# Re-timing the gate-projection fills around the mixer phase: fill schedule, the first evacuation beside the phase barrier, and the order of the sync queue's first loads

A Trainium2 kernel in raw Bass, reviewed for correctness before it was run.

## The reference

~~~python
import jax, jax.numpy as jnp
from jax import lax
import numpy as np
D_MODEL = 1024
BATCH = 1
SEQ = 1024
DEPTH = 1
MEM_LEN = 256
RW_HEADS = 8
RW_HEAD_DIM = 64
RW_WIDTH = RW_HEADS * RW_HEAD_DIM
DECAY_LORA = 64
AAA_LORA = 64
GATE_LORA = 128
RW_COLS = 3 * RW_WIDTH + DECAY_LORA + AAA_LORA + GATE_LORA
GN_EPS = 64e-5
ML_HEADS = 4
ML_HEAD_DIM = 128
ML_WIDTH = ML_HEADS * ML_HEAD_DIM
ML_CONV = 4
ML_CHUNK = 64
ML_COLS = 4 * ML_WIDTH + 2 * ML_HEADS
ML_NORM_EPS = 1e-6
IN_COLS = RW_COLS + ML_COLS + 2 * D_MODEL
D_FF = 2816
FFN_HALF = 0.5
XA_HEADS = 4
XA_HEAD_DIM = D_MODEL // XA_HEADS
NORM_EPS = 1e-5
kernel_name = "hybrid_rwkv7_mlstm_macaron_memxattn"
def _split(z, sizes):
    idx = np.cumsum(sizes)[:-1].tolist()
    return jnp.split(z, idx, axis=-1)
def _shift(u, j):
    if j == 0:
        return u
    return jnp.pad(u[:, :-j], ((0, 0), (j, 0), (0, 0)))
def _rmsnorm(x, g):
    xf = x.astype(jnp.float32)
    r = xf * lax.rsqrt(jnp.mean(xf * xf, axis=-1, keepdims=True) + NORM_EPS)
    return (r * g.astype(jnp.float32)).astype(x.dtype)
def _swiglu(h, w_gate, w_up, w_down):
    return (jax.nn.silu(h @ w_gate) * (h @ w_up)) @ w_down
def _causal_conv(u, w, b):
    out = b
    for j in range(ML_CONV):
        out = out + w[j] * _shift(u, j)
    return out
def _rwkv7_scan(r, decay, k, v, kk, kka):
    bsz, _, nh, n = r.shape
    def step(state, xs):
        r_t, w_t, k_t, v_t, kk_t, b_t = xs
        sa = jnp.einsum('bhvk,bhk->bhv', state, -kk_t)
        state = (state * w_t[:, :, None, :] + sa[..., None] * b_t[:, :, None, :]
                 + v_t[..., None] * k_t[:, :, None, :])
        return state, jnp.einsum('bhvk,bhk->bhv', state, r_t)
    xs = tuple(jnp.moveaxis(t, 1, 0) for t in (r, decay, k, v, kk, kka))
    init = jnp.zeros((bsz, nh, n, n), jnp.float32)
    _, y = lax.scan(step, init, xs)
    return jnp.moveaxis(y, 0, 1)
def _mlstm_chunkwise(q, k, v, i_pre, f_pre):
    bsz, seq, nh, dk = q.shape
    dv = v.shape[-1]
    nc, cl = seq // ML_CHUNK, ML_CHUNK
    def chunks(t):
        t = t.astype(jnp.float32).reshape((bsz, nc, cl, nh) + t.shape[3:])
        return jnp.moveaxis(t, 3, 1)
    q = chunks(q) * (dk ** -0.5)
    k, v = chunks(k), chunks(v)
    ig = chunks(i_pre)
    b = jnp.cumsum(jax.nn.log_sigmoid(chunks(f_pre)), axis=-1)
    b_end = b[..., -1]
    log_w_end = b_end[..., None] - b + ig
    m_chunk = jnp.max(log_w_end, axis=-1)
    w_end = jnp.exp(log_w_end - m_chunk[..., None])
    c_chunk = jnp.einsum('bhcl,bhclv,bhclk->bhcvk', w_end, v, k)
    n_chunk = jnp.einsum('bhcl,bhclk->bhck', w_end, k)
    def step(carry, xs):
        c, n, m = carry
        be, mc, cc, nck = xs
        m_new = jnp.maximum(be + m, mc)
        dec = jnp.exp(be + m - m_new)
        sc = jnp.exp(mc - m_new)
        c_new = dec[..., None, None] * c + sc[..., None, None] * cc
        n_new = dec[..., None] * n + sc[..., None] * nck
        return (c_new, n_new, m_new), (c, n, m)
    init = (jnp.zeros((bsz, nh, dv, dk), jnp.float32),
            jnp.zeros((bsz, nh, dk), jnp.float32),
            jnp.zeros((bsz, nh), jnp.float32))
    xs = tuple(jnp.moveaxis(t, 2, 0) for t in (b_end, m_chunk, c_chunk, n_chunk))
    _, (c_prev, n_prev, m_prev) = lax.scan(step, init, xs)
    c_prev = jnp.moveaxis(c_prev, 0, 2)
    n_prev = jnp.moveaxis(n_prev, 0, 2)
    m_prev = jnp.moveaxis(m_prev, 0, 2)
    causal = jnp.tril(jnp.ones((cl, cl), dtype=bool))
    log_d = jnp.where(causal, b[..., :, None] - b[..., None, :] + ig[..., None, :], -jnp.inf)
    log_inter = b + m_prev[..., None]
    m_row = jnp.maximum(log_inter, jnp.max(log_d, axis=-1))
    p = jnp.exp(log_d - m_row[..., None]) * jnp.einsum('bhcsk,bhcrk->bhcsr', q, k)
    w_inter = jnp.exp(log_inter - m_row)
    num = (jnp.einsum('bhcsr,bhcrv->bhcsv', p, v)
           + w_inter[..., None] * jnp.einsum('bhcvk,bhcsk->bhcsv', c_prev, q))
    den = jnp.sum(p, axis=-1) + w_inter * jnp.einsum('bhck,bhcsk->bhcs', n_prev, q)
    h = num / jnp.maximum(jnp.abs(den), jnp.exp(-m_row))[..., None]
    return jnp.moveaxis(h, 1, 3).reshape(bsz, seq, nh, dv)
def _token_mix(h, w_in, rw_mu, rw_w0, rw_w2, rw_a0, rw_a2, rw_g2, rw_k_k, rw_k_a, rw_r_k,
               rw_gn_w, rw_gn_b, ml_conv_w, ml_conv_b, ml_i_b, ml_f_b, ml_norm,
               w_up_rw, w_up_ml, w_out):
    bsz, seq, _ = h.shape
    f32 = jnp.float32
    z = h @ w_in
    z_rw, z_ml, z_gate = _split(z, [RW_COLS, ML_COLS, 2 * D_MODEL])
    z_rw = z_rw + (_shift(z_rw, 1) - z_rw) * rw_mu
    r, k, v, w_d, a_d, g_d = _split(z_rw, [RW_WIDTH] * 3 + [DECAY_LORA, AAA_LORA, GATE_LORA])
    w_raw = (rw_w0 + jnp.tanh(w_d) @ rw_w2).astype(f32)
    decay = jnp.exp(-jnp.exp(-jax.nn.softplus(-w_raw) - 0.5))
    a = jax.nn.sigmoid((rw_a0 + a_d @ rw_a2).astype(f32))
    g = (jax.nn.sigmoid(g_d) @ rw_g2).astype(f32)
    def heads(t):
        return t.astype(f32).reshape(bsz, seq, RW_HEADS, RW_HEAD_DIM)
    kf = k.astype(f32)
    kk = heads(kf * rw_k_k)
    kk = kk / jnp.maximum(jnp.linalg.norm(kk, axis=-1, keepdims=True), 1e-12)
    k_mod = heads(kf * (1.0 + (a - 1.0) * rw_k_a))
    r_h, v_h, a_h, w_h = heads(r), heads(v), heads(a), heads(decay)
    y = _rwkv7_scan(r_h, w_h, k_mod, v_h, kk, kk * a_h)
    mu = jnp.mean(y, axis=-1, keepdims=True)
    var = jnp.mean(jnp.square(y - mu), axis=-1, keepdims=True)
    gn_w = rw_gn_w.astype(f32).reshape(RW_HEADS, RW_HEAD_DIM)
    gn_b = rw_gn_b.astype(f32).reshape(RW_HEADS, RW_HEAD_DIM)
    y = (y - mu) * lax.rsqrt(var + GN_EPS) * gn_w + gn_b
    y = y + jnp.sum(r_h * k_mod * rw_r_k, axis=-1, keepdims=True) * v_h
    y_rw = y.reshape(bsz, seq, RW_WIDTH) * g
    q2, k2, v2, o2, i_pre, f_pre = _split(z_ml, [ML_WIDTH] * 4 + [ML_HEADS] * 2)
    qk = jax.nn.silu(_causal_conv(jnp.concatenate([q2, k2], axis=-1), ml_conv_w, ml_conv_b))
    q2, k2 = _split(qk, [ML_WIDTH, ML_WIDTH])
    def mh(t):
        return t.reshape(bsz, seq, ML_HEADS, ML_HEAD_DIM)
    hm = _mlstm_chunkwise(mh(q2), mh(k2), mh(v2), i_pre + ml_i_b, f_pre + ml_f_b)
    mu = jnp.mean(hm, axis=-1, keepdims=True)
    var = jnp.mean(jnp.square(hm - mu), axis=-1, keepdims=True)
    hm = ((hm - mu) * lax.rsqrt(var + ML_NORM_EPS)).reshape(bsz, seq, ML_WIDTH)
    y_ml = hm * ml_norm.astype(f32) * jax.nn.sigmoid(o2.astype(f32))
    g_a, g_b = _split(z_gate, [D_MODEL, D_MODEL])
    dt = h.dtype
    merged = (jax.nn.sigmoid(g_a) * (y_rw.astype(dt) @ w_up_rw)
              + jax.nn.sigmoid(g_b) * (y_ml.astype(dt) @ w_up_ml))
    return merged @ w_out
def _memory_attention(hq, hm, wq, wkv, wo):
    bsz, seq, _ = hq.shape
    mlen = hm.shape[1]
    q = (hq @ wq).reshape(bsz, seq, XA_HEADS, XA_HEAD_DIM)
    k, v = _split(hm @ wkv, [D_MODEL, D_MODEL])
    k = k.reshape(bsz, mlen, XA_HEADS, XA_HEAD_DIM)
    v = v.reshape(bsz, mlen, XA_HEADS, XA_HEAD_DIM)
    s = jnp.einsum('bshd,bmhd->bhsm', q, k).astype(jnp.float32) * (XA_HEAD_DIM ** -0.5)
    p = jax.nn.softmax(s, axis=-1).astype(hq.dtype)
    o = jnp.einsum('bhsm,bmhd->bshd', p, v).reshape(bsz, seq, D_MODEL)
    return o @ wo
def setup_inputs(seed: int = 0) -> dict:
    key = jax.random.key(seed)
    ks = iter(jax.random.split(key, 64))
    d = D_MODEL
    def nrm(shape, scale):
        return jax.random.normal(next(ks), (DEPTH,) + shape, jnp.float32) * scale
    def gain(shape):
        return 1.0 + 0.05 * jax.random.normal(next(ks), (DEPTH,) + shape, jnp.float32)
    def unif(shape, lo, hi):
        return jax.random.uniform(next(ks), (DEPTH,) + shape, jnp.float32, lo, hi)
    return {
        "x": jax.random.normal(next(ks), (BATCH, SEQ, d), jnp.float32),
        "mem": jax.random.normal(next(ks), (BATCH, MEM_LEN, d), jnp.float32),
        "ffn1_norm": gain((d,)),
        "ffn1_w_gate": nrm((d, D_FF), d ** -0.5),
        "ffn1_w_up": nrm((d, D_FF), d ** -0.5),
        "ffn1_w_down": nrm((D_FF, d), D_FF ** -0.5),
        "mix_norm": gain((d,)),
        "w_in": nrm((d, IN_COLS), d ** -0.5),
        "rw_mu": unif((RW_COLS,), 0.0, 1.0),
        "rw_w0": unif((RW_WIDTH,), -4.0, 1.0),
        "rw_w2": nrm((DECAY_LORA, RW_WIDTH), 0.5 * DECAY_LORA ** -0.5),
        "rw_a0": nrm((RW_WIDTH,), 0.1),
        "rw_a2": nrm((AAA_LORA, RW_WIDTH), AAA_LORA ** -0.5),
        "rw_g2": nrm((GATE_LORA, RW_WIDTH), GATE_LORA ** -0.5),
        "rw_k_k": 0.85 + nrm((RW_WIDTH,), 0.05),
        "rw_k_a": gain((RW_WIDTH,)),
        "rw_r_k": nrm((RW_HEADS, RW_HEAD_DIM), 0.1),
        "rw_gn_w": gain((RW_WIDTH,)),
        "rw_gn_b": nrm((RW_WIDTH,), 0.01),
        "ml_conv_w": nrm((ML_CONV, 2 * ML_WIDTH), ML_CONV ** -0.5),
        "ml_conv_b": nrm((2 * ML_WIDTH,), 0.01),
        "ml_i_b": unif((ML_HEADS,), -2.0, 0.0),
        "ml_f_b": unif((ML_HEADS,), 3.0, 6.0),
        "ml_norm": gain((ML_WIDTH,)),
        "w_up_rw": nrm((RW_WIDTH, d), RW_WIDTH ** -0.5),
        "w_up_ml": nrm((ML_WIDTH, d), ML_WIDTH ** -0.5),
        "w_out": nrm((d, d), d ** -0.5),
        "xa_norm": gain((d,)),
        "mem_norm": gain((d,)),
        "xa_wq": nrm((d, d), d ** -0.5),
        "xa_wkv": nrm((d, 2 * d), d ** -0.5),
        "xa_wo": nrm((d, d), d ** -0.5),
        "ffn2_norm": gain((d,)),
        "ffn2_w_gate": nrm((d, D_FF), d ** -0.5),
        "ffn2_w_up": nrm((d, D_FF), d ** -0.5),
        "ffn2_w_down": nrm((D_FF, d), D_FF ** -0.5),
        "final_norm": 1.0 + 0.05 * jax.random.normal(next(ks), (d,), jnp.float32),
    }
def reference(x, mem, ffn1_norm, ffn1_w_gate, ffn1_w_up, ffn1_w_down, mix_norm, w_in,
              rw_mu, rw_w0, rw_w2, rw_a0, rw_a2, rw_g2, rw_k_k, rw_k_a, rw_r_k, rw_gn_w, rw_gn_b,
              ml_conv_w, ml_conv_b, ml_i_b, ml_f_b, ml_norm, w_up_rw, w_up_ml, w_out,
              xa_norm, mem_norm, xa_wq, xa_wkv, xa_wo,
              ffn2_norm, ffn2_w_gate, ffn2_w_up, ffn2_w_down, final_norm):
    for l in range(DEPTH):
        x = x + FFN_HALF * _swiglu(_rmsnorm(x, ffn1_norm[l]), ffn1_w_gate[l], ffn1_w_up[l], ffn1_w_down[l])
        x = x + _token_mix(_rmsnorm(x, mix_norm[l]), w_in[l], rw_mu[l], rw_w0[l], rw_w2[l], rw_a0[l],
                           rw_a2[l], rw_g2[l], rw_k_k[l], rw_k_a[l], rw_r_k[l], rw_gn_w[l], rw_gn_b[l],
                           ml_conv_w[l], ml_conv_b[l], ml_i_b[l], ml_f_b[l], ml_norm[l],
                           w_up_rw[l], w_up_ml[l], w_out[l])
        x = x + _memory_attention(_rmsnorm(x, xa_norm[l]), _rmsnorm(mem, mem_norm[l]),
                                  xa_wq[l], xa_wkv[l], xa_wo[l])
        x = x + FFN_HALF * _swiglu(_rmsnorm(x, ffn2_norm[l]), ffn2_w_gate[l], ffn2_w_up[l], ffn2_w_down[l])
    return _rmsnorm(x, final_norm)
_drawn_inputs = setup_inputs
def setup_inputs(seed=0):
    import zlib
    import numpy as np
    out = dict(_drawn_inputs(seed))
    spreads = {}
    factors = {'rw_w2': 5.193,
     'rw_a0': 5.178,
     'rw_k_k': 8.0,
     'rw_k_a': 4.004,
     'rw_gn_w': 4.241,
     'rw_gn_b': 8.0,
     'ml_conv_b': 8.0,
     'ml_i_b': 8.0,
     'ml_norm': 4.173,
     'xa_norm': 8.0,
     'mem_norm': 7.798,
     'ffn2_norm': 2.974}
    for name, (base, spread) in spreads.items():
        noise = np.random.default_rng([zlib.crc32(name.encode()), seed]).standard_normal(out[name].shape)
        drawn = base * np.exp(spread * noise) if base else spread * noise
        out[name] = __import__('jax').numpy.asarray(drawn.astype(out[name].dtype))
    for name, factor in factors.items():
        out[name] = (out[name] * factor).astype(out[name].dtype)
    return out
~~~

## The kernel before

This version passed the check below.

Parts that the change does not touch are left out, as marked.

~~~python
from contextlib import ExitStack, nullcontext
import numpy as np
import concourse.bass as bass
from concourse import mybir
P = 128
D = 1024
T = 1024
KD = D // P
HALF = 512
NHALF = T // HALF
MEM = 256
FF = 2816
FFC = FF // P
FF_PARTS = (8, 8, 6)
SEG = 128
NSEG = T // SEG
NH = 8
HD = 64
RC = 4
MH = 4
XH = 4
RW_UNITS = 14
ML_UNITS = 16
GATES = 2 * KD
FILLS = GATES * NHALF
FILL_AT = (5, 8, 11, 14, 16, 19, 22, 25, 28)
PLAIN = 2
HROWS = 2 * KD + 1
LEVELS = 7
SMALL = 4
DEC = SEG + 1
EPS = 1e-5
GN_EPS = 64e-5
ML_EPS = 1e-6
KAPPA = float(np.exp(-0.5)) / 2
ML_SCALE = P ** -0.5
XA_SCALE = (D // XH) ** -0.5
ALU = mybir.AluOpType
ACT = mybir.ActivationFunctionType
F32 = mybir.dt.float32
F32R = mybir.dt.float32r
U32 = mybir.dt.uint32
AX_X = mybir.AxisListType.X
C_ID, C_ONES, C_HONES, C_LOW, C_UP, C_UPEQ, C_LEV = (n * P for n in range(7))
C_ADD = C_LEV + LEVELS * P
C_RST = C_ADD + P
C_SEL = C_RST + RC * DEC
C_RSC = C_SEL + MH * P
NCONST = C_RSC + 1
CONSTS = 2
VECS = [("ffn1_norm", 8), ("mix_norm", 8), ("xa_norm", 8), ("mem_norm", 8), ("ffn2_norm", 8), ("final_norm", 8),
        ("rw_mu", 14), ("rw_w0", 4), ("rw_a0", 4), ("rw_k_k", 4), ("rw_k_a", 4), ("rw_r_k", 4), ("rw_gn_w", 4),
        ("rw_gn_b", 4), ("conv_w0", 8), ("conv_w1", 8), ("conv_w2", 8), ("conv_w3", 8), ("conv_b", 8),
        ("ml_norm", 4)]
VCOL = {}
NVEC = 0
# ... lines 57 to 59 left out
class Steps:
    def __init__(self, sem, names):
        self.sem, self.names, self.n = sem, names, len(names)
        self.where = {name: k + 1 for k, name in enumerate(names)}
        self.next = 0
        assert len(self.where) == self.n
    def sig(self, name):
        assert self.names[self.next % self.n] == name, (name, self.names[self.next % self.n])
# ... lines 68 to 71 left out
L_PE, L_ACT, L_POOL = ["lora"], ["th", "ad", "tw", "ta", "gt"], ["kkr", "sq"]
F_PE = (["ss", "bonus", "aT", "vT", "bT", "kT", "A", "Mu", "am0T", "B", "W1", "E1", "Mv"]
        + [x for n in range(2, LEVELS) for x in ((f"W{n}", f"V{n - 1}", f"E{n}") if n - 1 > SMALL else (f"W{n}", f"E{n}"))]
        + ["F", f"V{LEVELS - 1}", "UQ", "Wst", "Z", "gate"])
F_ACT = (["P", "Pi", "lnn", "rinv", "atok", "vtok", "btok", "ktok", "Wc1"]
         + [x for n in range(2, LEVELS) for x in (f"Wc{n}", f"Tc{n - 1}")] + [f"Tc{LEVELS - 1}", "W1c", "Zc", "gev"])
F_DVE = (["dec", "scan", "hend", "cc", "gs", "av", "gu", "kmod", "ssc", "n1", "n2", "rin", "kk", "kka",
          "alpha", "beta", "bv", "pend", "A", "am0", "Mu", "U0", "B", "U1", "T1", "S0s", "Mv"]
         + [x for n in range(2, LEVELS) for x in ((f"U{n}", f"T{n}") if n <= SMALL else (f"U{n}",))] + ["Q", "Uf"])
F_POOL = ["rk", "rkb", "kap", "rho", "T0"] + [f"am{n}" for n in range(1, LEVELS)] + ["IU"]
B_PE = ["U", "Y", "dS", "mean", "var"]
B_ACT = ["Un", "Y0", "Y1", "lnv", "rsv"]
B_DVE = ["dS", "S", "yc", "ve", "g1", "g2", "g3", "y1"]
B_POOL = ["bvb", "ysq", "y2", "y3", "y4"]
M_PE = ["kT", "vT", "S", "den", "num", "mean", "var", "dC", "dN"]
M_ACT = ["gtok", "ktok", "E", "nm", "vtok", "D", "aden", "lnv", "rsv"]
M_DVE = ["arg", "P", "qe", "dmax", "rec0", "rec", "hm", "yc", "ve", "g1", "g2", "g3", "y1", "C", "N"]
M_POOL = ["kw", "dec", "ysq", "y2", "y3"]
XP_PE, XP_ACT, XP_DVE = ["S"], ["q", "e"], ["mx", "nmx", "r", "p"]
XO_PE, XO_ACT, XO_DVE = ["T", "O"], ["pt", "hi"], ["lo"]
ROWS_SEQ, ROWS_ACT, FINAL_SEQ = 11, 2, 52
def layer_kernel(nc, a, out):
    ctx = ExitStack()
    sems = {}
    def sem(name):
        if name not in sems:
            sems[name] = ctx.enter_context(nc.semaphore(name))
        return sems[name]
    def dram(name, shape):
        return nc.dram_tensor(name, shape, F32, kind="Internal").ap()
    x_park = dram("x_park", [P, KD, T])
    zrw_d = dram("zrw_d", [RW_UNITS, P, T])
    zml_d = dram("zml_d", [ML_UNITS, P, T])
    gates_d = dram("gates_d", [2, KD, P, T])
    gw_d = dram("gw_d", [GATES, P, 2 * KD * P])
    h_d = dram("h_d", [NHALF, P, HROWS * HALF])
    rows_d = dram("rows_d", [3, MH, T])
# ... lines 109 to 142 left out
    ROW = 4 * T
# ... lines 144 to 172 left out
    AL = mix("AL", (P, 2, NH, SEG), F32R)
# ... lines 174 to 179 left out
    ynw = ysq
    zm = mix("zm", (P, ML_UNITS, SEG))
    gtok = mix("gtok", (P, MH))
    gtoks = nc.alloc_sbuf_tensor_at("gtoks", [P, NSEG * MH], F32, offset=(base + 4 * C_SEL + 31) // 32 * 32)
# ... lines 184 to 186 left out
    CN = mix("CN", (P, 2, MH, SEG))
# ... lines 188 to 212 left out
    KB = 1024
# ... lines 214 to 228 left out
    G = [nc.alloc_psum_tensor(f"G{n}", [P, NHALF, HALF], F32) for n in range(4)]
# ... lines 230 to 279 left out
    bc_in = sem("bc_in")
    zo_in = sem("zo_in")
    rows_made = sem("rows_made")
    gtoks_pe, gtoks_made = sem("gtoks_pe"), sem("gtoks_made")
# ... lines 284 to 309 left out
    ACT_STEPS = (nsq_act, nh_act, mh_act, mg_act, l_act, f_act, b_act, m_act, xp_act, xo_act)
    DVE_STEPS = (nsq_dve, nh_dve, mh_dve, rp_dve, cv_dve, mg_dve, f_dve, b_dve, m_dve, xp_dve, xo_dve)
    PE_STEPS = (l_pe, f_pe, b_pe, m_pe, xp_pe, xo_pe)
    POOL_STEPS = (l_pool, f_pool, b_pool, m_pool)
    MIX_FREE, MIX_READY, MIX_DONE = 1, 2, 3
# ... lines 315 to 325 left out
    def runs():
        u = 0
        for names, n, tiles, first in stream:
            yield names, n, tiles, first, u
            u += n * len(names)
    staged = {("rw_in", PLAIN): 0, ("ml_in", 2 * MH): RW_UNITS - PLAIN}
    assert RW_UNITS - PLAIN + MH == GATES
    gates_u = gates_d.rearrange("n k p t -> (n k) p t")
    block = ctx.enter_context(nc.Block())
    class Count:
# ... lines 336 to 338 left out
        def advance(self, unit=0, act=0, dve=0, a=0, z=0, norm=0, norms=0):
# ... lines 340 to 345 left out
            self.norms += norms
    def barrier(eng, c):
        arrive(eng, c)
        meet(eng, c)
    def arrive(eng, c):
        c.phase += 1
        eng.drain().then_inc(phase_end, 1)
    def meet(eng, c):
        eng.wait_ge(phase_end, 3 * c.phase)
    def segment_fills(i):
        return range(FILL_AT[i], FILL_AT[i + 1])
    def loop(eng, n):
        return eng.Fori(0, n) if n > 1 else nullcontext(0)
# ... lines 359 to 375 left out
    def _(sp):
        def segment(ap, i):
            return ap.rearrange("u p t -> p u t")[:, :, bass.ds(i * SEG, SEG)]
        def decays(i):
# ... lines 380 to 382 left out
        def gate_weights(f):
            k = f % 2
            sp.dma_start(gw[:, k].rearrange("p s c -> p (s c)").bitcast(F32), gw_d[f % GATES]).then_inc(gw_in[k], 16)
        def tokens_part(q):
            rows = slice(q * HROWS // MH, (q + 1) * HROWS // MH)
            cols = slice(rows.start * HALF, rows.stop * HALF)
            sp.dma_start(hq[:, rows, :].rearrange("p n t -> p (n t)").bitcast(F32), h_d[0][:, cols]).then_inc(hq_part[q], 16)
        def tokens(h):
            sp.dma_start(hq[:].rearrange("p n t -> p (n t)").bitcast(F32), h_d[h]).then_inc(hq_in, 16)
        def fill_weights(f):
            sp.wait_ge(fill_made, f + 1)
            if f + 2 < FILLS:
                gate_weights(f + 2)
        def fill_store(f):
            sp.wait_ge(ev_made, f + 2)
            if f + 1 == GATES:
                tokens(1)
            h = f // GATES
            sp.dma_start(gates_u[f % GATES][:, h * HALF:(h + 1) * HALF], ev[:, f % 2]).then_inc(ev_out[f % 2], 16)
        def segment_io(i):
            more = i < NSEG - 1
            for f in segment_fills(i):
                fill_weights(f)
                fill_store(f)
                if f == FILL_AT[i] and more:
                    sp.wait_ge(*f_dve.at("Mu", i))
                    sp.dma_start(zs[:], segment(zrw_d, i + 1)).then_inc(zs_in, 16)
                    sp.wait_ge(*m_dve.at("qe", i))
                    sp.dma_start(zm[:, 0:3 * MH], segment(zml_d[0:3 * MH], i + 1)).then_inc(zm_in, 16)
            sp.wait_ge(*m_pool.at("y3", i))
            sp.dma_start(segment(y_d[0:RC], i), myo[:]).then_inc(ym_out, 16)
            if more:
                decays(i + 1)
                sp.dma_start(zm[:, 3 * MH:], segment(zml_d[3 * MH:], i + 1)).then_inc(zo_in, 16)
        def mixers_io():
            for k in range(2):
                sp.wait_ge(gw_out[k], (GATES // 2 + 1) * 16)
                gate_weights(k)
            sp.wait_ge(phase_end, 3 * MIX_FREE)
            sp.dma_start(zs[:], segment(zrw_d, 0)).then_inc(zs_in, 16)
            for f in range(2):
                fill_weights(f)
            sp.wait_ge(rows_out, 3 * 16)
            decays(0)
            for r in range(2):
                sp.wait_ge(z_out[r], (RW_UNITS // 2 + 2 * MH + 1) * 16)
            sp.dma_start(zm[:, 0:3 * MH], segment(zml_d[0:3 * MH], 0)).then_inc(zm_in, 16)
            sp.dma_start(zm[:, 3 * MH:], segment(zml_d[3 * MH:], 0)).then_inc(zo_in, 16)
            for f in range(FILL_AT[0]):
                if f >= 2:
                    fill_weights(f)
                fill_store(f)
            for i in range(NSEG):
                segment_io(i)
            for f in range(FILL_AT[NSEG], FILLS - 2):
                fill_weights(f)
                fill_store(f)
            sp.wait_ge(phase_end, 3 * MIX_DONE)
        for k in range(2):
            sp.sem_inc(gw_out[k], 16)
            sp.sem_inc(ev_out[k], 16)
        for names, n, tiles, first, u0 in runs():
            w, m = tiles * P, len(names)
            def load(k, name, idx, u):
                sp.wait_ge(split_made, u + (credit - 1))
                sp.dma_start(raw[:, k, 0:w], a[name][idx]).then_inc(raw_in[k], 16)
            def store_split(k, g):
                sp.wait_ge(gate_split, g * 2 + 6)
                sp.dma_start(gw_d[g], gw[:, k].rearrange("p s c -> p (s c)").bitcast(F32)).then_inc(gw_out[k], 16)
            if names == ["up"]:
                mixers_io()
            if names == ["ml_in"] and first == 3 * MH:
                sp.wait_ge(h_out, (2 * NHALF + 1) * 16)
                for u in range(n):
                    load((u0 + u) % 2, names[0], first + u, u0 + u)
                    tokens_part(u)
                continue
            if names == ["wkv"]:
                for u in range(2):
                    load((u0 + u) % 2, "wkv", u, u0 + u)
                sp.wait_ge(unit_used, u0 + credit)
                for u in range(2, n):
                    sp.dma_start(rawkv[:, u - 2, :], a["wkv"][u]).then_inc(kv_in[u - 2], 16)
# ... lines 466 to 468 left out
            def body(i, peeled):
                for r in range(rounds):
# ... lines 471 to 473 left out
                    if stage is not None:
                        g = i * rounds + (r + stage)
                        if peeled and r == 0:
                            sp.wait_ge(nrm_made, 1)
                            sp.wait_ge(store, KD * 16)
                        sp.wait_ge(gate_split, g * 2 + 2)
                        sp.dma_start(graw[:, r], a["gates_in"][g]).then_inc(graw_in[r], 16)
                        if not (peeled and r == 0):
                            store_split(1 - r, g - 1)
            if stage == 0 or names == ["up"]:
# ... lines 484 to 492 left out
            if stage:
                store_split(1, GATES - 1)
    @block.gpsimd
    def _(pool):
# ... lines 497 to 509 left out
        def iteration(i, front, back, more=True):
            F, B, M = f_pool, b_pool, m_pool
# ... lines 512 to 520 left out
            if back:
                tt(bvb[:], bv[:], vbc("rw_gn_b", SEG), ALU.add).then_inc(*B.sig("bvb"))
            if front:
                pool.wait_ge(*f_dve.at("kmod", i))
                tt(rkb[:], zs[:, 0:4, :], kmod[:], ALU.mult).then_inc(*F.sig("rk"))
# ... lines 526 to 531 left out
            if back:
                pool.wait_ge(*b_dve.at("yc", j))
                tt(ysq[:], Ys[:], Ys[:], ALU.mult).then_inc(*B.sig("ysq"))
            if not front:
                output()
                return
# ... lines 538 to 542 left out
            for n in range(1, LEVELS):
# ... lines 544 to 547 left out
                tt(AL[:, n % 2], Am[:], copies(C_LEV + n * P), ALU.mult).then_inc(*F.sig(f"am{n}"))
                if n == 3 and back:
                    output()
                if n == 4:
# ... lines 552 to 563 left out
            pool.wait_ge(ym_out, i * 16 + 16)
            pool.wait_ge(zo_in, i * 16 + 16)
            tt(myo[:], hm[:], zm[:, 12:16, :], ALU.mult).then_inc(*M.sig("y3"))
        nc.gpsimd.memset(zero[:], 0.0).then_inc(zero_made, 1)
        pool.wait_ge(zero_made, 1)
        aside = 0
        for names, n, tiles, first, u0 in runs():
            w, total = tiles * P, n * len(names)
            if names == ["wkv"]:
                aside = len(kv_in) // 2
                pool.wait_ge(split_made, u0 + n + credit)
                continue
# ... lines 576 to 601 left out
    def _(pe):
# ... lines 603 to 611 left out
        def product(bank, k, tiles, hi, lo, chunk_ready=None):
            if chunk_ready:
                for n, t in enumerate(tiles):
                    chunk_ready(t)
                    for h in range(NHALF):
                        cols = slice(h * HALF, (h + 1) * HALF)
                        last = tile3(bank[:, h, :], k, t, hi[:, n, cols], lo[:, n, cols], n == 0, n == len(tiles) - 1)
                return last
            for h in range(NHALF):
                cols = slice(h * HALF, (h + 1) * HALF)
                for n, t in enumerate(tiles):
                    last = tile3(bank[:, h, :], k, t, hi[:, n, cols], lo[:, n, cols], n == 0, n == len(tiles) - 1)
            return last
        def unit_ready(u):
# ... lines 626 to 638 left out
        def gemm(n, by, tiles=8, hi=hhi, lo=hlo, chunk_ready=None, after_first=None):
            count = c.act if by == "act" else c.dve
            def body(i, first):
                for r in range(min(n, 2)):
# ... lines 643 to 645 left out
                    product(bank, (c.unit + r) % 2, range(tiles), hi, lo,
                            chunk_ready if first and r == 0 else None).then_inc(unit_used, 1)
                    if first and r == 0 and after_first:
                        after_first()
            pairs(n, chunk_ready, body)
# ... lines 651 to 665 left out
        def ffn(nt):
            for part, n in enumerate(FF_PARTS):
                def body(i, first):
                    for r in range(2):
                        act_bank(i * 2 + (c.act + r))
                        unit_ready(i * 4 + (c.unit + 2 * r))
                        product(bank_act(c.act + r), (c.unit + 2 * r) % 2, range(KD), hhi, hlo,
                                norm_chunk if first and r == 0 else None).then_inc(unit_used, 1)
                        if first and r == 0:
                            norm(nt, T)
                            c.norm += 4
# ... lines 677 to 689 left out
                nc.tensor.matmul(G[1][:, 0, r * P:(r + 1) * P], loraw[0:HD, 0, r * P:(r + 1) * P], lora[0:HD, :],
                                 start=True, stop=True)
                last = nc.tensor.matmul(G[1][:, 1, r * P:(r + 1) * P], loraw[HD:P, 0, r * P:(r + 1) * P],
                                        lora[HD:P, :], start=True, stop=True)
            last.then_inc(*l_pe.sig("lora"))
        made = [0]
        def fill(n):
            for _ in range(n):
                f, at = divmod(made[0], 3 * KD)
                t, way = divmod(at, 3)
                k = f % 2
                if at == 0:
                    if f == 0:
                        for q in range(MH):
                            pe.wait_ge(hq_part[q], 16)
                    if f == GATES:
                        pe.wait_ge(hq_in, 16)
                    pe.wait_ge(gw_in[k], (f // 2 + 1) * 16)
                    pe.wait_ge(ev_made, f + 1)
                last = nc.tensor.matmul(G[3][:, 1, :], gw[:, k, way == 2, t * P:(t + 1) * P],
                                        hq[:, t + (way == 1) * KD, :], start=at == 0, stop=at == 3 * KD - 1)
                if at == 3 * KD - 1:
                    last.then_inc(fill_made, 1)
                made[0] += 1
        unit = 3 * KD
        early = dict(s1=3, s2=2, s3=5, s4=4, s5=4, s6=6)
        middle = dict(s7=5, a1=6, b1=4, b2=4, b3=5)
        late = dict(a4=4, b4=5, a5=3, b5=4, a6=2, b6=4, F=2)
        slots = [{**early, **middle, **late} for _ in range(NSEG)]
        slots[0] = {**slots[0], "s1": unit, "s2": unit, "s3": unit, "s4": 6, "s5": 8, "s6": 10}
        slots[GATES // 4 - 1] = {**early, **middle}
        slots += [dict(x1=6, x2=6, x3=12, x4=3 * unit)]
        assert sum(sum(x.values()) for x in slots) + 2 * unit == FILLS * unit
        def iteration(i, front, back, more=True):
            F, B, M = f_pe, b_pe, m_pe
            j = i - 1
            g0, g1, g2, m0, m1 = G[0], G[1], G[2], G[3][:, 0, :], G[3][:, 1, :]
            heads = [(e * RC + r, e, r, slice(e * HD, (e + 1) * HD)) for r in range(RC) for e in range(2)]
            def turn(dst, src):
                for r in range(RC):
                    last = nc.tensor.transpose(dst[:, r * P:(r + 1) * P], src[:, r, :], con(C_ID))
                return last
            def gram(left, right, dst):
                for n, e, r, rows in heads:
                    last = nc.tensor.matmul(dst[:, e, r * P:(r + 1) * P], left[rows, r, :], right[rows, r, :],
                                            start=True, stop=True)
                return last
            def eight(dst, left, right):
                for n in range(NH):
                    last = nc.tensor.matmul(flat(dst[:])[:, n * P:(n + 1) * P], left[:, n, :], right[:, n, :],
                                            start=True, stop=True)
                return last
            def gates(slot):
                fill(slots[min(i, NSEG)].get(slot, 0))
            def turned(n):
                for h in range(NH):
                    last = nc.tensor.matmul(flat(g2[:])[:, h * P:(h + 1) * P], Ur[:, h, :], idr[:, 0:P], start=True,
                                            stop=True)
                return last.then_inc(*F.sig(f"V{n}"))
            if front:
                gates("s1")
                pe.wait_ge(*f_act.at("Zc", i - 1))
# ... lines 752 to 754 left out
            if back:
# ... lines 756 to 762 left out
                last.then_inc(*B.sig("U"))
            gates("s3" if front else "x1")
            if back:
                pe.wait_ge(*b_act.at("Un", j))
# ... lines 767 to 775 left out
                last.then_inc(*B.sig("Y"))
                if front:
                    pe.wait_ge(*l_act.at("ta", i))
                for n, e, r, rows in heads:
# ... lines 780 to 784 left out
                last.then_inc(*B.sig("dS"))
            if front:
                pe.wait_ge(zm_in, i * 16 + 16)
                pe.wait_ge(*m_dve.at("ve", i - 1))
                pe.wait_ge(*m_dve.at("N", i - 1))
                turn(m0, zm[:, MH:2 * MH, :]).then_inc(*M.sig("kT"))
                gates("s4")
                pe.wait_ge(*l_act.at("ta", i))
# ... lines 793 to 796 left out
                pe.wait_ge(*m_act.at("ktok", i))
                turn(m0, zm[:, 2 * MH:3 * MH, :]).then_inc(*M.sig("vT"))
                gates("s5")
                pe.wait_ge(*f_dve.at("alpha", i))
# ... lines 801 to 808 left out
            else:
                gates("x2")
            if back:
                pe.wait_ge(*b_act.at("Y1", j))
                nc.tensor.matmul(g2[:, 0, :], con(C_HONES), flat(Ys[:]), start=True, stop=True).then_inc(*B.sig("mean"))
            if front:
                pe.wait_ge(*f_act.at("ktok", i))
                gram(alpha, beta, g1).then_inc(*F.sig("A"))
                pe.wait_ge(*f_pool.at("rho", i))
                gram(beta, rho, g0).then_inc(*F.sig("Mu"))
            else:
                gates("x3")
            if back:
                pe.wait_ge(*b_pool.at("ysq", j))
                nc.tensor.matmul(g2[:, 1, :], con(C_HONES), flat(ysq[:]), start=True, stop=True).then_inc(*B.sig("var"))
            if not front:
                arrive(pe, c)
                gates("x4")
                return
            pe.wait_ge(*m_act.at("vtok", i))
            for h in range(MH):
                last = nc.tensor.matmul(m0[:, h * SEG:(h + 1) * SEG], zm[:, MH + h, :], zm[:, h, :], start=True, stop=True)
            last.then_inc(*M.sig("S"))
            gates("s6")
# ... lines 833 to 908 left out
        def merge():
            def output_chunk(t):
                pe.wait_ge(y_lo, t + 1)
            def half(i, r, n, first):
# ... lines 913 to 919 left out
                last = product(bank, (c.unit + r) % 2, range(n * RC, (n + 1) * RC),
                               yhi[:, n * RC:(n + 1) * RC, :], ylo[:, n * RC:(n + 1) * RC, :],
                               output_chunk if first and r == 0 else None)
                if n == 1:
                    last.then_inc(unit_used, 1)
# ... lines 925 to 929 left out
        def keys_values():
# ... lines 931 to 954 left out
            c.advance(unit=KD, act=KD // 2)
        def attend(i, front, back):
            g0, g1, g2, g3 = G
            j = i - 1
            if back:
# ... lines 960 to 964 left out
                last.then_inc(*xo_pe.sig("T"))
            if front:
                pe.wait_ge(*xp_act.at("e", i - 1))
                pe.wait_ge(*xp_act.at("q", i))
# ... lines 969 to 993 left out
        c.act += 1
        arrive(pe, c)
        fill(2 * unit)
        barrier(pe, c)
        ahead(0)
        for i in range(NSEG):
            iteration(i, True, i > 0, more=i < NSEG - 1)
        iteration(NSEG, False, True)
        assert made[0] == FILLS * unit
        meet(pe, c)
        merge()
        def merged_chunk(t):
# ... lines 1006 to 1012 left out
        keys_values()
        barrier(pe, c)
        pipelined(pe, attend)
        barrier(pe, c)
        gemm(KD, "dve", hi=ahi, lo=alo)
        ffn(nt_b[:])
        norm(nt_b[:], T)
    @block.scalar
    def _(act):
# ... lines 1022 to 1159 left out
        def iteration(i, front, back, more=True):
            F, B, M = f_act, b_act, m_act
            j = i - 1
            g0, g1, g2, m0, m1 = G[0], G[1], G[2], G[3][:, 0, :], G[3][:, 1, :]
            if front:
                log_exp_tables()
                activation(gtok[:], gtoks[:, bass.ds(i * MH, MH)], ACT.Copy).then_inc(*M.sig("gtok"))
# ... lines 1167 to 1169 left out
            if back:
                act.wait_ge(*b_pe.at("U", j))
                activation(Un[:].rearrange("p (e r) v -> p e (r v)", e=2), g2[:, :, 0:RC * HD], ACT.Copy,
                           scale=-1.0).then_inc(*B.sig("Un"))
            if front:
                act.wait_ge(*f_dve.at("ssc", i))
                activation(flat(rinv[:]), flat(ssc[:]), ACT.Ln, scale=2.0 ** 20).then_inc(*F.sig("lnn"))
# ... lines 1177 to 1179 left out
            if back:
                act.wait_ge(*b_pe.at("Y", j))
                act.wait_ge(*b_pool.at("y4", j - 1))
                for e in range(2):
                    rows = slice(e * HD, (e + 1) * HD)
                    activation(flat(Ys[rows]), g2[rows, e, :], ACT.Copy).then_inc(*B.sig(f"Y{e}"))
            if front:
                act.wait_ge(*m_pe.at("kT", i))
                activation(flat(mktok[:]), m0, ACT.Copy).then_inc(*M.sig("ktok"))
# ... lines 1189 to 1204 left out
            if back:
# ... lines 1206 to 1208 left out
                activation(flat(yrs[:]), flat(yrs[:]), ACT.Exp, scale=-0.5).then_inc(*B.sig("rsv"))
            if not front:
                store_output(j)
                return
# ... lines 1213 to 1295 left out
        def keys_values():
# ... lines 1297 to 1306 left out
            c.advance(unit=2 * KD, act=KD + KD // 2)
        def attend(i, front, back):
            g0, g1, g2, g3 = G
            j = i - 1
            if front:
                act.wait_ge(*xp_pe.at("S", i - 1))
                activation(qs[:], qT[:, :, bass.ds(i * SEG, SEG)], ACT.Copy).then_inc(*xp_act.sig("q"))
            if back:
                act.wait_ge(*xo_pe.at("T", j))
                activation(pxt[:].rearrange("p h m t -> p (h m t)"), flat(g1[:]), ACT.Copy).then_inc(*xo_act.sig("pt"))
            if front:
                act.wait_ge(*xp_dve.at("nmx", i))
                for h in range(XH):
# ... lines 1320 to 1339 left out
        project_ml()
        barrier(act, c)
        act.dma_start(loraw[:, 0, :], a["lora_wa"]).then_inc(x_in, 16)
        act.dma_start(loraw[:, 1, :], a["lora_g"]).then_inc(x_in, 16)
        act.wait_ge(x_in, 4 * 16)
        values_stored()
        barrier(act, c)
        pipelined(act, iteration, ahead)
        act.wait_ge(ym_out, (NSEG + 1) * 16)
        barrier(act, c)
        split_load(y_d, yhi)
        merge()
# ... lines 1352 to 1364 left out
        keys_values()
        barrier(act, c)
        pipelined(act, attend)
        barrier(act, c)
        residual("ffn2_norm", hhi)
        ffn(None, None, nms_b[:])
# ... lines 1371 to 1376 left out
    def _(dve):
# ... lines 1378 to 1516 left out
            c.advance(unit=2 * n, act=2 * n, z=n)
        def newton(S, names, r, v, w, i):
            stt(flat(w[:]), flat(r[:]), -0.5, flat(r[:]), ALU.mult, ALU.mult).then_inc(*S.sig(names[0]))
            dve.wait_ge(*S.at(names[0], i))
            tt(flat(w[:]), flat(w[:]), flat(v[:]), ALU.mult).then_inc(*S.sig(names[1]))
            dve.wait_ge(*S.at(names[1], i))
            stt(flat(r[:]), flat(w[:]), 1.5, flat(r[:]), ALU.add, ALU.mult).then_inc(*S.sig(names[2]))
            dve.wait_ge(*S.at(names[2], i))
        def empty_fill(f):
            dve.wait_ge(fill_made, f + 1)
            dve.wait_ge(ev_out[f % 2], (f // 2 + 1) * 16)
            tt(ev[:, f % 2], G[3][:, 1, :], hq[:, 2 * KD].bitcast(F32), ALU.mult).then_inc(ev_made, 1)
        def iteration(i, front, back):
            F, B, M = f_dve, b_dve, m_dve
            j = i - 1
            g0, g1, g2, m0, m1 = G[0], G[1], G[2], G[3][:, 0, :], G[3][:, 1, :]
            def copies(col, n=NH):
                return con(col).unsqueeze(1).to_broadcast([P, n, P])
            def three(ap):
                return ap.rearrange("p (n t) -> p n t", t=SEG)
            def gram(name, dst, src, mask):
                nc.vector.copy_predicated(dst[:], copies(mask).bitcast(U32), three(flat(src[:]))).then_inc(*F.sig(name))
            def output_variance():
                dve.wait_ge(*b_pe.at("var", j))
                ts(flat(yve[:]), g2[:, 1, :], 1.0 / HD, GN_EPS, ALU.mult, ALU.add).then_inc(*B.sig("ve"))
            def output_norm():
                dve.wait_ge(*b_act.at("rsv", j))
                newton(B, ("g1", "g2", "g3"), yrs, yve, ynw, j)
                tt(Ys[:], Ys[:], yrs[:], ALU.mult).then_inc(*B.sig("y1"))
            def gate_half(n):
                if front and n < len(segment_fills(i)):
                    empty_fill(FILL_AT[i] + n)
            if front:
                dve.wait_ge(*l_act.at("tw", i))
                ts(dec[:, :, 1:DEC], dec[:, :, 1:DEC], 1.0, None, ALU.add).then_inc(*F.sig("dec"))
                dve.wait_ge(*F.at("dec", i))
                nc.vector.tensor_tensor_scan(flat(cum[:]), con(C_RST, RC * DEC), flat(dec[:]), 0.0, ALU.mult,
                                             ALU.add).then_inc(*F.sig("scan"))
                dve.wait_ge(*F.at("scan", i))
                ts(hend[:], cum[:, :, DEC - 1:DEC], 0.5, None, ALU.mult).then_inc(*F.sig("hend"))
                dve.wait_ge(*F.at("hend", i))
                tt(dec[:], cum[:], hend[:].to_broadcast([P, RC, DEC]), ALU.subtract).then_inc(*F.sig("cc"))
                dve.wait_ge(*l_act.at("gt", i))
                ts(gsig[:], gsig[:], 0.5, 0.5, ALU.mult, ALU.add).then_inc(*F.sig("gs"))
                dve.wait_ge(*l_act.at("ta", i))
                ts(ga[:], ga[:], 0.5, 0.5, ALU.mult, ALU.add).then_inc(*F.sig("av"))
                dve.wait_ge(*F.at("av", i))
                stt(gu[:], ga[:], -1.0, vbc("rw_k_a", SEG), ALU.add, ALU.mult).then_inc(*F.sig("gu"))
                dve.wait_ge(*F.at("gu", i))
                stt(flat(kmod[:]), flat(gu[:]), 1.0, zs[:, 4:8, :].rearrange("p r t -> p (r t)"), ALU.add,
                    ALU.mult).then_inc(*F.sig("kmod"))
                if not back:
                    empty_fill(2)
                dve.wait_ge(*f_pe.at("ss", i))
                ts(flat(ssc[:]), g0[:, 0, :], 1e-24, None, ALU.max).then_inc(*F.sig("ssc"))
            if front:
                dve.wait_ge(*f_act.at("rinv", i))
                newton(F, ("n1", "n2", "rin"), rinv, ssc, nw, i)
                tt(kk[:], kk[:], rinv[:], ALU.mult).then_inc(*F.sig("kk"))
                dve.wait_ge(*F.at("kk", i))
                tt(kka[:], kk[:], ga[:], ALU.mult).then_inc(*F.sig("kka"))
# ... lines 1578 to 1581 left out
                if not back:
                    for f in (3, 4):
                        empty_fill(f)
            if back:
                dve.wait_ge(*b_pe.at("dS", j))
                tt(St[:], S0s[:], g1[:, 1, 0:RC * HD].rearrange("p (r v) -> p r v", r=RC), ALU.add).then_inc(*B.sig("dS"))
                dve.wait_ge(*B.at("dS", j))
                tt(St[:], St[:], pend[:].to_broadcast([P, RC, HD]), ALU.mult).then_inc(*B.sig("S"))
            if front:
                dve.wait_ge(*f_pe.at("bonus", i))
                dve.wait_ge(*b_pool.at("bvb", j))
# ... lines 1593 to 1595 left out
            if back:
                dve.wait_ge(*b_pe.at("mean", j))
                stt(flat(Ys[:]), g2[:, 0, :], -1.0 / HD, flat(Ys[:]), ALU.mult, ALU.add).then_inc(*B.sig("yc"))
            if not front:
                empty_fill(FILL_AT[NSEG])
                output_variance()
                output_norm()
# ... lines 1603 to 1618 left out
            dve.wait_ge(*f_pe.at("B", i))
            stt(flat(qe[:]), zm[:, 0:MH, :].rearrange("p h t -> p (h t)"), ML_SCALE, flat(Eb[:]), ALU.mult,
                ALU.mult).then_inc(*M.sig("qe"))
            gram("B", Bm, g0, C_UP)
# ... lines 1623 to 1692 left out
        def merge():
            S = mg_dve
# ... lines 1695 to 1708 left out
            c.advance(unit=KD, act=KD, dve=KD)
        def attend(i, front, back):
            S, (g0, g1, g2, g3) = xp_dve, G
            j = i - 1
            if front:
                dve.wait_ge(*xp_pe.at("S", i))
                nc.vector.reduce_max(mx[:, 0:XH], flat(g0[:]).rearrange("p (h m) -> p h m", h=XH),
# ... lines 1716 to 1721 left out
                dve.wait_ge(*xo_pe.at("T", j))
                tt(px[:], sx[:], mx[:, 3 * XH:4 * XH].unsqueeze(2).to_broadcast([P, XH, MEM]),
                   ALU.mult).then_inc(*S.sig("p"))
            if back:
                dve.wait_ge(*xo_act.at("hi", j))
                cols = bass.ds(j * SEG, SEG)
                tt(alo[:, :, cols], flat(g2[:]).rearrange("p (k t) -> p k t", k=KD), ahi[:, :, cols].bitcast(F32),
                   ALU.subtract).then_inc(*xo_dve.sig("lo"))
        dve.wait_ge(vec_in, 16)
        step(ts(hw0[:], vec[:, VCOL["rw_w0"]:VCOL["rw_w0"] + 2 * RC], 0.5, None, ALU.mult))
        def x_loaded(k):
            dve.wait_ge(xc_in[k], 16)
        def x_reloaded(k):
            dve.wait_ge(xc_in[k], 2 * 16)
        split_chunks("ffn1_norm", hhi, hlo, nt_a[:], x_loaded)
        ffn("mix_norm", hhi, hlo, nt_a[:], nms_a[:])
        norm_root(T, nms_a[:], nrm[:], nt_a[:])
        dve.sem_inc(nrm_made, 1)
        dve.wait_ge(store, KD * 16)
        for r in range(2):
            step(nc.vector.memset(stg[:, r, 0:3], 0.0))
        project_rw()
        project_ml()
        project_values(1)
        mlstm_rows()
        project_values(1)
        mlstm_decays()
        dve.sem_inc(rows_made, 1)
        project_values(MH - 2)
        c.act += 1
        barrier(dve, c)
        step(nc.vector.tensor_copy(idr[:], con(C_ID)))
        for m in (Am, Bm, Mv, Mu):
            step(nc.vector.memset(m[:], 0.0))
        empty_fill(0)
        for m in (St, dec, CN):
            step(nc.vector.memset(m[:], 0.0))
        empty_fill(1)
        barrier(dve, c)
        for i in range(NSEG):
            iteration(i, True, i > 0)
        iteration(NSEG, False, True)
        arrive(dve, c)
        for f in range(FILL_AT[NSEG] + 1, FILLS):
            empty_fill(f)
        split_load(yhi, ylo)
        merge()
        residual(1.0, "xa_norm", ahi, alo, nt_b[:], x_reloaded)
        norm_root(T, nms_b[:], nrx[:], nt_b[:])
        step(nc.vector.memset(memr[:, 2, :], 0.0))
        dve.sem_inc(nr_made, 1)
        def queries(first, n):
            for k in range(first, first + n):
                output_ready(c.unit)
                tt(qT[:, k, :], flat(bank_act(c.act)[:]), nrx[:], ALU.mult).then_inc(act_free, 1)
                c.advance(unit=1, act=1)
        queries(0, 2)
        dve.wait_ge(x_in, 5 * 16)
        mem_squares()
        queries(2, 2)
        mem_norm()
        queries(4, 3)
        def key_weights(u):
            k, at = (first_kv + u) % 2, first_kv + u
            dve.wait_ge(hi_made, at + (credit + 1))
# ... lines 1787 to 1793 left out
        c.advance(unit=2 * KD, act=KD + KD // 2)
        barrier(dve, c)
        pipelined(dve, attend)
        barrier(dve, c)
        residual(1.0, "ffn2_norm", hhi, hlo, nt_b[:])
        ffn(None, None, None, nt_b[:], nms_b[:])
# ... lines 1800 to 1823 left out
def kernel(**inputs):
# ... lines 1825 to 1869 left out
    aps = {n: nc.dram_tensor(f"in_{n}", v.shape, F32, kind="ExternalInput").ap() for n, v in arrays.items()}
    out = nc.dram_tensor("out", [KD, P, T], F32, kind="ExternalOutput").ap()
# ... lines 1872 to 1875 left out
~~~

## The change

The gate projections run as 32 fills of 24 matmuls each, woven into idle PE time of the mixer segments. The change leaves the early slots of segments 3 and 4 empty, so the reload of `hq` for the second token half has time to land before fill 16. One more fill moves to the tail. Fill 0 is evacuated by the Vector engine while it waits for the others at the first mixer barrier, so PE can start fill 1 sooner. The sync queue defers the output-gate load of segment 0, which is needed late, behind the first fill stores.

~~~diff
--- before.py
+++ after.py
@@ -22,9 +22,9 @@
 RW_UNITS = 14
 ML_UNITS = 16
 GATES = 2 * KD
 FILLS = GATES * NHALF
-FILL_AT = (5, 8, 11, 14, 16, 19, 22, 25, 28)
+FILL_AT = (5, 8, 11, 14, 16, 18, 21, 24, 27)
 PLAIN = 2
 HROWS = 2 * KD + 1
 LEVELS = 7
 SMALL = 4
@@ -419,20 +419,19 @@
                 sp.wait_ge(gw_out[k], (GATES // 2 + 1) * 16)
                 gate_weights(k)
             sp.wait_ge(phase_end, 3 * MIX_FREE)
             sp.dma_start(zs[:], segment(zrw_d, 0)).then_inc(zs_in, 16)
-            for f in range(2):
-                fill_weights(f)
+            fill_weights(0)
             sp.wait_ge(rows_out, 3 * 16)
             decays(0)
             for r in range(2):
                 sp.wait_ge(z_out[r], (RW_UNITS // 2 + 2 * MH + 1) * 16)
             sp.dma_start(zm[:, 0:3 * MH], segment(zml_d[0:3 * MH], 0)).then_inc(zm_in, 16)
-            sp.dma_start(zm[:, 3 * MH:], segment(zml_d[3 * MH:], 0)).then_inc(zo_in, 16)
             for f in range(FILL_AT[0]):
-                if f >= 2:
+                if f:
                     fill_weights(f)
                 fill_store(f)
+            sp.dma_start(zm[:, 3 * MH:], segment(zml_d[3 * MH:], 0)).then_inc(zo_in, 16)
             for i in range(NSEG):
                 segment_io(i)
             for f in range(FILL_AT[NSEG], FILLS - 2):
                 fill_weights(f)
@@ -716,10 +715,10 @@
         middle = dict(s7=5, a1=6, b1=4, b2=4, b3=5)
         late = dict(a4=4, b4=5, a5=3, b5=4, a6=2, b6=4, F=2)
         slots = [{**early, **middle, **late} for _ in range(NSEG)]
         slots[0] = {**slots[0], "s1": unit, "s2": unit, "s3": unit, "s4": 6, "s5": 8, "s6": 10}
-        slots[GATES // 4 - 1] = {**early, **middle}
-        slots += [dict(x1=6, x2=6, x3=12, x4=3 * unit)]
+        slots[GATES // 4 - 1] = slots[GATES // 4] = {**middle, **late}
+        slots += [dict(x1=6, x2=6, x3=12, x4=4 * unit)]
         assert sum(sum(x.values()) for x in slots) + 2 * unit == FILLS * unit
         def iteration(i, front, back, more=True):
             F, B, M = f_pe, b_pe, m_pe
             j = i - 1
@@ -1543,9 +1542,10 @@
                 dve.wait_ge(*b_act.at("rsv", j))
                 newton(B, ("g1", "g2", "g3"), yrs, yve, ynw, j)
                 tt(Ys[:], Ys[:], yrs[:], ALU.mult).then_inc(*B.sig("y1"))
             def gate_half(n):
-                if front and n < len(segment_fills(i)):
+                n -= 3 - len(segment_fills(i))
+                if n >= 0:
                     empty_fill(FILL_AT[i] + n)
             if front:
                 dve.wait_ge(*l_act.at("tw", i))
                 ts(dec[:, :, 1:DEC], dec[:, :, 1:DEC], 1.0, None, ALU.add).then_inc(*F.sig("dec"))
@@ -1748,13 +1748,14 @@
         mlstm_decays()
         dve.sem_inc(rows_made, 1)
         project_values(MH - 2)
         c.act += 1
-        barrier(dve, c)
+        arrive(dve, c)
+        empty_fill(0)
+        meet(dve, c)
         step(nc.vector.tensor_copy(idr[:], con(C_ID)))
         for m in (Am, Bm, Mv, Mu):
             step(nc.vector.memset(m[:], 0.0))
-        empty_fill(0)
         for m in (St, dec, CN):
             step(nc.vector.memset(m[:], 0.0))
         empty_fill(1)
         barrier(dve, c)
~~~

## The check

The check is the build for the chip, then a run in the instruction-level simulator with its race detector on. The run must end, and the outputs must be finite and agree with the reference within bounds. The ways it can end:

A. it passes
B. a data race: two accesses to the same memory (SBUF, PSUM or DRAM) that nothing orders, a PSUM bank conflict among them
C. a semaphore race: a wait that different increments can meet, or an increment or clear that is not ordered with a wait and can change what the wait sees
D. deadlock or hang: instructions wait on each other for ever, whether the build finds the cycle, the simulator stops, or the run times out
E. NaN or inf turns up in an output or on the way
F. wrong values: finite, but they differ from the reference by more than the check allows
G. a read of memory that was never written or still holds another tile's data, or an access out of bounds
H. the build refuses the kernel: no space, an operand or instruction that the hardware rules do not allow, or a check of the builder such as low-precision accumulation
I. the chip stops the program with an error

## The review, before the run

**Fill counts.** `early`, `middle` and `late` sum to 24 each.
- Segment 0 issues 144 matmuls, segments 1, 2, 5, 6 and 7 issue 72 each, and segments 3 and 4 issue 48 each. The tail issues 6+6+12+96 = 120. The sum is 720, and 48 beforehand gives 768 = 32·24.
- PE makes fills 2–7, 8–10, 11–13, 14–15, 16–17, 18–20, 21–23 and 24–26, then 27 in x1–x3 and 28–31 in x4. `FILL_AT` matches.
- `gate_half` with two fills maps calls 1 and 2 to offsets 0 and 1, which matches `{**middle, **late}`.
- Dropping `front and` would index `FILL_AT[9]` if `gate_half` ran at `i = NSEG`. The visible drain path calls `empty_fill(FILL_AT[NSEG])` directly, so this looks safe.

**Weights and stores.** Fill 16 needs `gw_in[0]` at 9·16, and `fill_weights(14)` supplies the ninth load. Fill 31 needs `ev_out[1]` at 16·16, which is the initial credit plus 15 stores (1 to 29). Both hold.

**`hq` reload.** `tokens(1)` waits for `ev_made` 17. That follows the last PE and DVE reads of half 0, and fill 16 waits for `hq_in`. Safe.

**Sync queue.** `fill_weights(1)` now follows the `rows_out` and `z_out` waits and `fill_store(0)`. None of these needs fill 3, so there is no cycle. The first `zo_in` load waits for `empty_fill(4)`, and its visible reader is Pool's late `y3`. In segments 3 and 4 the next `zs` load now follows the middle fill. That is safe only if the look-ahead for the next segment sits after level 3. The `ta` wait before `dS` suggests that it sits near the end of an iteration.

**Phase barrier: least trusted.** `phase_end` is one counter fed by three engines, and `meet` waits for `3 * c.phase`. It cannot tell whose increments arrived. PE runs `arrive`, then `fill(2 * unit)`, then `barrier`, so it increments twice without waiting on `phase_end` in between.

Before the change this was sound. PE's second increment follows fill 1. Fill 1 starts on `pe.wait_ge(ev_made, f + 1)`, that is `ev_made` ≥ 2, which comes from `empty_fill(0)`. DVE issued that after its full barrier, so all three first arrivals preceded PE's second.

Now DVE runs `arrive(dve, c)`, `empty_fill(0)`, `meet(dve, c)`. This sequence becomes possible:
- PE arrives: 1. DVE arrives: 2.
- PE finishes fill 0. DVE evacuates it, and `ev_made` reaches 2.
- PE finishes fill 1 and arrives for phase 2: 3.

ACT may still be before its first arrival. The other visible inputs of fills 0 and 1 do not wait for it: `hq_part` and both initial `gw_in` loads are issued before the sync engine's `phase_end` wait. `ev_out` has its initial credit.

So DVE's wait for 3, and `sp.wait_ge(phase_end, 3 * MIX_FREE)`, can be met by {PE, DVE, ACT} or by {PE, DVE, PE}. In the second case DVE goes on to write `idr` and the masks, and the sync queue loads `zs`, without ACT having released the area. ACT's own meet is safe, because PE's second arrival follows DVE's first. The wait for 6 still needs everyone.

In real time ACT probably arrives during the 48 fill matmuls, so the values would likely be right. A detector that judges ordering rather than timing should object to the wait.

**Other risks of the move.** `ev` is now written before the barrier. If its bytes overlay something ACT still reads, that is a data race, and the layout is not shown. The bank `G[3][:, 1, :]` is read only after `fill_made`, so it is safe. There is no deadlock: PE does not wait on the phase before fill 0. Arithmetic, shapes and dtypes are unchanged.

Chances: A 31%, B 8%, C 50%, D 6%, E 0.5%, F 1%, G 1%, H 2%, I 0.5%.
Forecast: C.

## The result

The version failed with a semaphore race.

~~~text
SemaphoreRace: PE (I-4114) increments semaphore 138:phase_end from 4 to 5 and is not ordered after SP (I-535)'s wait for it >= 3, which can be met by Activation (I-10926) (incremented it to 3) and also by this update: on hardware the wait may pass after either.
~~~

## The repair

A later version passed the same check. Against the failing version:

~~~diff
--- before.py
+++ after.py
@@ -987,18 +987,19 @@
         act_bank(c.act)
         pe.wait_ge(rows_made, 1)
         for n in range(NSEG):
             last = nc.tensor.matmul(bank_act(c.act)[:, 0, n * MH:(n + 1) * MH], grow[:, n * SEG:(n + 1) * SEG],
                                     cst[0:MH, C_ID:C_ID + MH], start=True, stop=True)
         last.then_inc(gtoks_pe, 1)
         c.act += 1
         arrive(pe, c)
         fill(2 * unit)
+        meet(pe, c)
         barrier(pe, c)
         ahead(0)
         for i in range(NSEG):
             iteration(i, True, i > 0, more=i < NSEG - 1)
         iteration(NSEG, False, True)
         assert made[0] == FILLS * unit
         meet(pe, c)
         merge()
         def merged_chunk(t):
~~~

## Why

**The fault.** `phase_end` is one counter that PE, ACT and DVE all raise through `arrive`. A first-phase wait asks only for a total: `eng.wait_ge(phase_end, 3 * c.phase)` in `meet`, and `sp.wait_ge(phase_end, 3 * MIX_FREE)` on the sync queue, both 3. The total means "all three have arrived" only if no engine can add its second increment before all first increments are in.

PE runs `arrive(pe, c)`, `fill(2 * unit)`, `barrier(pe, c)`. The barrier opens with a second `arrive`, and no wait on `phase_end` stands between the two. In the passing version the order came indirectly:
- Fill 1 waits on `pe.wait_ge(ev_made, f + 1)`, which is 2.
- The sync engine's `ev_made` wait of `f + 2` shows that evacuating fill `f` brings `ev_made` to `f + 2`. So 2 comes from `empty_fill(0)`.
- DVE issued `empty_fill(0)` after its whole first barrier, so PE's second increment followed all three first ones.

The change replaced that barrier with `arrive(dve, c)`, `empty_fill(0)`, `meet(dve, c)`. Now `ev_made` can reach 2 before DVE has seen 3, and the indirect link to ACT is gone. This order becomes possible:
- PE's first arrival gives 1, and DVE's first gives 2.
- DVE evacuates fill 0, and PE completes fill 1.
- PE's second arrival gives 3, with ACT still short of its first.

Nothing visible holds fills 0 and 1 back for ACT's arrival. Their `hq_part` and first two `gw_in` loads are issued before the sync engine's phase wait, and `ev_out` starts with a credit.

**The message.** In the simulated run ACT made the third increment. PE's "from 4 to 5" fits its second arrival: its first is among the three, and its third comes only after the mixer iterations. The wait for 3 on SP fits the `MIX_FREE` line, as `MIX_FREE` is 1. The checker found that PE's update could also have met that wait. DVE's own `meet` has the same defect by the code, though the message names only SP.

**The repair.** The single added line, `meet(pe, c)` after `fill(2 * unit)`, runs with `c.phase` at 1, so PE waits for 3 before its second arrival. At that point PE and DVE can have contributed one increment each: DVE's second lies behind its own `meet`. The third must therefore be ACT's. With PE's second held behind all first arrivals, only first arrivals can meet a wait for 3, for SP and DVE alike.

This is a cure, not a silencing: it restores the missing order. It does not order PE after SP's wait itself, and it need not, since the count is already 3 from the right engines. The early evacuation of fill 0 stays, and PE waits on `phase_end` only after both fills.

**Unrelated lines.** `FILL_AT`, the slot table, the new `gate_half` offset and the moved `zo_in` load stand unchanged in the version that passed. They had no part in this failure.

**Not settled.** The run does not show who raised the count to 4. ACT's second arrival and DVE's second are both possible. Moving `empty_fill(0)` back behind a full first barrier should also restore the order (not run).

## On a chip

It could do harm on a chip: the architecture page says the engines run in parallel and synchronise only through semaphores, so a late ACT would let the sync queue load `zs` and DVE write `idr`, `Am`, `Bm`, `Mv` and `Mu` before ACT had released the phase. Whether those bytes overlap anything ACT still uses is not shown. In the simulated run ACT arrived third, so the harm depends on timing.

## The review in hindsight

The review forecast C and named the mechanism the tool reported. The step that decided it was to ask which increments can make up a total of three: "It cannot tell whose increments arrived." It then compared the old order with the new one, finding that `ev_made` ≥ 2 had carried DVE's completed barrier to PE and no longer did. Checking that the `hq_part` loads, the `gw_in` loads and the `ev_out` credit do not wait for ACT's first arrival closed the other visible routes by which the order might have survived.

It named `sp.wait_ge(phase_end, 3 * MIX_FREE)` as one of the two exposed waits, and that is the one in the message. Its remark that ACT would probably arrive in time agrees with the run, where ACT raised the count to 3 and PE's update came at 4 to 5. It offered no repair, though its argument points straight at a `meet` on PE before the second arrival.

## What to carry to other kernels

When several engines raise one barrier counter and the wait is for a total, check that no engine can raise it a second time before every engine has raised it once. Splitting a barrier into arrive, work and meet can publish a signal from the middle that used to imply the whole barrier, so follow that signal to every engine that relied on it. An engine that arrives twice should wait for the first total before its second arrival, unless its other waits already put that arrival after every engine's first. The DMA page records the same arithmetic for transfers that share one semaphore: a later one's increments can fill the count meant for an earlier one.
